# A change to a kernel

A Trainium2 kernel in Tile. Each change is traced through the code before it is run; then its result is given, and at the end why.

## The inputs

From the reference program:

~~~python
D_MODEL = 1024
BATCH = 1
SEQ = 256
DEPTH = 2
CHUNK = 64
D_MIX = D_MODEL
CONV_GROUPS = 8
CONV_GROUP_DIM = 64
W_CONV = CONV_GROUPS * CONV_GROUP_DIM
CONV_K = 3
LRU_HEADS = 8
LRU_HEAD_DIM = 64
W_LRU = LRU_HEADS * LRU_HEAD_DIM
LRU_CONV_K = 4
RG_C = 8.0
D_IN_TOT = 3 * W_CONV + 2 * W_LRU
D_FF = 3584
N_EXPERTS = 8
TOP_K = 2
N_DENSE = (DEPTH + 1) // 2
N_MOE = DEPTH // 2
EPS = 1e-6
kernel_name = "hybrid_shortconv_rglru_moe_trunk"
_drawn_inputs = setup_inputs
def setup_inputs(seed: int = 0) -> dict:
    key = jax.random.key(seed)
    ks = jax.random.split(key, 24)
    f32 = jnp.float32
    nrm = lambda k, shape, fan_in: jax.random.normal(k, shape, f32) * (fan_in ** -0.5)
    u = jax.random.uniform(ks[11], (DEPTH, W_LRU), f32, minval=0.9, maxval=0.999)
    a0 = u ** (1.0 / RG_C)
    lam = jnp.log(a0) - jnp.log1p(-a0)
    return {
        "x": jax.random.normal(ks[0], (BATCH, SEQ, D_MODEL), f32),
        "norm_mix": 1.0 + 0.02 * jax.random.normal(ks[1], (DEPTH, D_MODEL), f32),
        "norm_ffn": 1.0 + 0.02 * jax.random.normal(ks[2], (DEPTH, D_MODEL), f32),
        "norm_final": 1.0 + 0.02 * jax.random.normal(ks[3], (D_MODEL,), f32),
        "w_in": nrm(ks[4], (DEPTH, D_MODEL, D_IN_TOT), D_MODEL),
        "conv_w": nrm(ks[5], (DEPTH, CONV_K, W_CONV), CONV_K),
        "lru_conv_w": nrm(ks[6], (DEPTH, LRU_CONV_K, W_LRU), LRU_CONV_K),
        "lru_conv_b": 0.02 * jax.random.normal(ks[7], (DEPTH, W_LRU), f32),
        "lru_wa": nrm(ks[8], (DEPTH, LRU_HEADS, LRU_HEAD_DIM, LRU_HEAD_DIM), LRU_HEAD_DIM),
        "lru_ba": 0.02 * jax.random.normal(ks[9], (DEPTH, W_LRU), f32),
        "lru_wx": nrm(ks[10], (DEPTH, LRU_HEADS, LRU_HEAD_DIM, LRU_HEAD_DIM), LRU_HEAD_DIM),
        "lru_bx": 0.02 * jax.random.normal(ks[12], (DEPTH, W_LRU), f32),
        "lru_lambda": lam,
        "w_out": nrm(ks[13], (DEPTH, D_MIX, D_MODEL), D_MIX),
        "ffn_w_gate": nrm(ks[14], (N_DENSE, D_MODEL, D_FF), D_MODEL),
        "ffn_w_up": nrm(ks[15], (N_DENSE, D_MODEL, D_FF), D_MODEL),
        "ffn_w_down": nrm(ks[16], (N_DENSE, D_FF, D_MODEL), D_FF),
        "w_router": nrm(ks[17], (N_MOE, D_MODEL, N_EXPERTS), D_MODEL),
        "moe_w_gate": nrm(ks[18], (N_MOE, N_EXPERTS, D_MODEL, D_FF), D_MODEL),
        "moe_w_up": nrm(ks[19], (N_MOE, N_EXPERTS, D_MODEL, D_FF), D_MODEL),
        "moe_w_down": nrm(ks[20], (N_MOE, N_EXPERTS, D_FF, D_MODEL), D_FF),
    }
def setup_inputs(seed=0):
    import zlib
    import numpy as np
    out = dict(_drawn_inputs(seed))
    spreads = {}
    factors = {'norm_final': 8.996, 'lru_ba': 26.99, 'lru_bx': 8.0}
    for name, (base, spread) in spreads.items():
        noise = np.random.default_rng([zlib.crc32(name.encode()), seed]).standard_normal(out[name].shape)
        drawn = base * np.exp(spread * noise) if base else spread * noise
        out[name] = __import__('jax').numpy.asarray(drawn.astype(out[name].dtype))
    for name, factor in factors.items():
        out[name] = (out[name] * factor).astype(out[name].dtype)
    return out
~~~

## The kernel

This version passes the check below. Parts that the changes do not touch are left out, as marked.

~~~python
from contextlib import ExitStack
import concourse.bass as bass
import concourse.tile as tile
from concourse import mybir
from concourse._compat import with_exitstack
F32 = mybir.dt.float32
F16 = mybir.dt.float16
I32 = mybir.dt.int32
AF = mybir.ActivationFunctionType
OP = mybir.AluOpType
PSUM = bass.MemoryType.PSUM
P = 128
T = 256
D = 1024
KD = D // P
NE = 8
NG = 14
CAP = 80
EPS = 1e-6
SX = 16.0
SY = 4.0
SW = 256.0
IN_SCALE = 1.0 / (SX * SW)
OUT_SCALE = 1.0 / (SY * SW)
RAW = 11
PAIRS = 5
SPLIT = 9
MOE = 28 + 3 * NG
SPARE = (("gw", "ig"), ("a", "th"), ("cs", "r"))
LEAD = (7.0, 3.0)
FIRST_SPARE = MOE + 9 + RAW
TOGETHER = FIRST_SPARE + len(SPARE)
_SMALL = {}
_n = 0
for _name, _w in (("nm", 16), ("nf", 16), ("nl", 8), ("cw", 24), ("lw", 32), ("lb", 8), ("ba", 8),
                  ("bx", 8), ("lam", 8), ("wr", 64)):
    _SMALL[_name] = (_n, _n + _w)
    _n += _w
NSMALL = _n
NORMS = 40
@with_exitstack
def trunk(ctx: ExitStack, tc: tile.TileContext, x, w, we, small, gates, last, out):
    nc = tc.nc
    V, S, PE, G = nc.vector, nc.scalar, nc.tensor, nc.gpsimd
    const = ctx.enter_context(tc.tile_pool(name="const", bufs=1))
    rawp = ctx.enter_context(tc.tile_pool(name="rawp", bufs=PAIRS))
    spl = ctx.enter_context(tc.tile_pool(name="spl", bufs=SPLIT))
    wk = ctx.enter_context(tc.tile_pool(name="wk", bufs=1))
    pp = ctx.enter_context(tc.tile_pool(name="pp", bufs=4, space=PSUM))
    def t4(n, shape=(P, 4, T), dt=F32, **kw):
        return wk.tile(list(shape), dt, name=n, tag=n, **kw)
    def mm(shape=(P, 2, T), dt=F32):
        return pp.tile(list(shape), dt, name="mm", tag="mm", bufs=4)
    def acc(shape=(P, 2, T), dt=F32):
        return pp.tile(list(shape), dt, name="acc", tag="acc", bufs=4)
    xT = t4("xT", (P, KD, T))
    for k in range(0, KD, 2):
        nc.sync.dma_start(xT[:, k:k + 2], x[:, k:k + 2])
    sm = const.tile([P, NSMALL], F32, name="sm")
    nc.sync.dma_start(sm[:, :NORMS], small[:, :NORMS])
    par = {n: sm[:, a:b] for n, (a, b) in _SMALL.items()}
    raw, parts = {}, {}
    state = {"loaded": 0, "split": 0, "experts": False}
    NT = MOE + 3 * NG * NE
    def load(upto):
        while state["loaded"] < min(upto, NT, NT if state["experts"] else FIRST_SPARE):
            i = state["loaded"]
            at = i - FIRST_SPARE
            if 0 <= at < len(SPARE):
                raw[i] = [(slice(j * 1024, (j + 1) * 1024), t4(n, (P, 1024))) for j, n in enumerate(SPARE[at])]
            else:
                t = space(i)
                raw[i] = [(sl, t[:, sl]) for sl in pieces(i)]
            if i >= TOGETHER and i + 1 < NT - 2:
                raw[i + 1] = [(slice(0, 2048), space(i + 1))]
                nc.sync.dma_start(state["pair"], we[(i - MOE + 1) // 2].rearrange("p h c -> p (h c)"))
                state["loaded"] += 2
                continue
            for sl, t in raw[i]:
                nc.sync.dma_start(t, (w[i] if i < MOE else we[(i - MOE + 1) // 2][:, (i - MOE + 1) % 2])[:, sl])
            state["loaded"] += 1
    def space(i):
        if i == MOE + 18:
            return state["half"][:, :2048]
        if i == MOE + 19:
            return t4("extra", (P, 2048))
        k = (i + (i >= TOGETHER)) % 2
        if k == 0:
            state["pair"] = rawp.tile([P, 4096], F32, name="raw")
        if i == MOE + 4:
            state["half"] = state["pair"]
        return state["pair"][:, k * 2048:(k + 1) * 2048]
    def pieces(i):
        n = 2 if i in (0, NT - 2, NT - 1) else 1
        return [slice(j * 2048 // n, (j + 1) * 2048 // n) for j in range(n)]
    def split_pieces(r, t, step=2048):
        for sl, src in r:
            n = sl.stop - sl.start
            for k in range(0, n, step):
                to = slice(sl.start + k, sl.start + min(k + step, n))
                yield t[:, 0, to], t[:, 1, to], src[:, k:min(k + step, n)]
    def heads(r, t, step=2048):
        for hi, _, src in split_pieces(r, t, step):
            S.activation(hi, src, AF.Copy, scale=SW)
    def tails(r, t, step=2048):
        for hi, lo, src in split_pieces(r, t, step):
            V.scalar_tensor_tensor(lo, src, SW, hi, op0=OP.mult, op1=OP.subtract)
    def split_tile(i, r):
        t = spl.tile([P, 2, 2048], F16, name="hl")
        for piece in split_pieces(r, t):
            hi, lo, src = piece
            S.activation(hi, src, AF.Copy, scale=SW)
            V.scalar_tensor_tensor(lo, src, SW, hi, op0=OP.mult, op1=OP.subtract)
        parts[i] = [t[:, 0], t[:, 1]]
    def whole(i):
        return i >= MOE and ((i - MOE) % 6 == 5 or i == FIRST_SPARE)
    def split(upto):
        while state["split"] < min(upto, NT):
            i = state["split"]
            load(i + 1)
            if whole(i):
                parts[i] = [t[:, k:k + D] for _, t in raw.pop(i) for k in range(0, t.shape[1], D)]
            else:
                split_tile(i, raw.pop(i))
            state["split"] += 1
            load(i + 1 + RAW)
    def gate_weights(l):
        t = t4("gw", (P, 2, 4, P))
        nc.sync.dma_start(t, gates[:, l])
        return t
    load(3)
    nc.sync.dma_start(sm[:, NORMS:], small[:, NORMS:])
    load(4)
    gw = {0: gate_weights(0)}
    load(RAW)
    jp = const.tile([P, P], I32, name="jp")
    G.iota(jp, pattern=[[1, P]], base=0, channel_multiplier=-1)
    identf = const.tile([P, P], F32, name="identf")
    V.tensor_scalar(identf, jp, 0.0, None, op0=OP.is_equal)
    onesf = const.tile([P, 1], F32, name="onesf")
    V.memset(onesf, 1.0)
    early = const.tile([P, 1], F32, name="early")
    S.activation(early, onesf, AF.Sqrt)
    nsp = const.tile([P, 8], F32, name="nsp")
    psp = const.tile([P, 8], F32, name="psp")
    lws = const.tile([P, 32], F32, name="lws")
    wrg = const.tile([P, KD, NE], F32, name="wrg")
    def constants():
        lam = par["lam"]
        lt = const.tile([P, 6, 8], F32, name="lt")
# ... lines 151 to 169 left out
    def squares(ssq, sqs):
        V.tensor_tensor(sqs[0], sqs[0], sqs[1], op=OP.add)
        V.tensor_tensor(sqs[0][:, 0:2], sqs[0][:, 0:2], sqs[0][:, 2:4], op=OP.add)
        V.tensor_tensor(ssq, sqs[0][:, 0], sqs[0][:, 1], op=OP.add)
    def rows(sqs):
        ms = acc((P, 2))
        for n, sq in enumerate(sqs):
            for c in range(2):
                PE.matmul(ms[:, c:c + 1], sq[:, c * P:(c + 1) * P], onesf, start=(n == 0 and c == 0),
                          stop=(n == len(sqs) - 1), skip_group_check=True)
        sd = wk.tile([P, 2], F32, name="sd", bufs=2)
        r = wk.tile([P, 2], F32, name="rn", bufs=2)
        V.tensor_scalar(sd, ms, 1.0 / (D * SX * SX), EPS / (SX * SX), op0=OP.mult, op1=OP.add)
        S.activation(sd, sd, AF.Sqrt)
        V.reciprocal(r, sd)
        return r, sd
    def spread(cols, o):
        for c in range(2):
            PE.transpose(o[:, c * P:(c + 1) * P], cols[:, c:c + 1].to_broadcast([P, P]), identf)
    def limited(sd):
        sdl = wk.tile([P, 2], F32, name="sdl", bufs=2)
        rl = wk.tile([P, 2], F32, name="rl", bufs=2)
        V.tensor_scalar(sdl, sd, 1.0 / (8.0 * SX), None, op0=OP.max)
        V.reciprocal(rl, sdl)
        o = mm((P, T))
        spread(rl, o)
        rs = wk.tile([P, T], F32, name="rs", bufs=2)
        S.activation(rs, o, AF.Copy)
        nrm["rs"], nrm["sdl"] = rs, sdl
    def chunk(h, k, gcol, scale):
        xs = wk.tile([P, T], F32, name="xs", bufs=2)
        V.scalar_tensor_tensor(xs, xT[:, k], gcol[:, k:k + 1], scale, op0=OP.mult, op1=OP.mult)
        S.activation(h[:, 0, k], xs, AF.Copy)
        V.tensor_tensor(h[:, 1, k], xs, h[:, 0, k], op=OP.subtract)
    def first_norm(gcol):
        sqs = [t4("uc"), t4("ge")]
        for k in range(KD):
            S.activation(sqs[k // 4][:, k % 4], xT[:, k], AF.Square)
            if k % 2:
                V.tensor_tensor(sqs[k // 4][:, k % 4], sqs[k // 4][:, k % 4 - 1], sqs[k // 4][:, k % 4], op=OP.add)
# ... lines 210 to 217 left out
    def residual(accs, gcol):
# ... lines 219 to 225 left out
        def sums():
            ssq = wk.tile([P, T], F32, name="ssq")
            squares(ssq, sqs)
            r, sd = rows([ssq])
            q = wk.tile([P, 2], F32, name="q", bufs=2)
            V.scalar_tensor_tensor(q, r, IN_SCALE, nrm["sdl"], op0=OP.mult, op1=OP.mult)
            got["q"], got["sd"] = q, sd
        def finish():
            o = acc((P, T))
            spread(got["q"], o)
            nrm["rr"] = wk.tile([P, T], F32, name="rr", bufs=2)
            S.activation(nrm["rr"], o, AF.Copy)
            return got["sd"]
        return h, sums, finish
    def both(row):
        return row[:, None, :].to_broadcast([P, 2, T])
    def mm3(o, wt, cols, a_hi, a_lo, start, stop):
        PE.matmul(o, wt[0][:, cols], a_hi, start=start, stop=False, skip_group_check=True)
        PE.matmul(o, wt[0][:, cols], a_lo, start=False, stop=False, skip_group_check=True)
        PE.matmul(o, wt[1][:, cols], a_hi, start=False, stop=stop, skip_group_check=True)
    pos = {"t": 0}
    def take(n=1):
        i = pos["t"]
        pos["t"] += n
        return list(range(i, i + n))
    def proj(h, look):
        (i,) = take()
        split(i + 1)
        wt = parts.pop(i)
        o = mm()
        for k in range(KD):
            for c in range(2):
                mm3(o[:, c], wt, slice(k * 256 + c * P, k * 256 + (c + 1) * P), h[:, 0, k], h[:, 1, k],
                    start=(k == 0 and c == 0), stop=(k == KD - 1))
        split(i + 1 + look)
        return o
    def mixer(l, h, sums, finish, later):
# ... lines 263 to 296 left out
        if rr is not None:
            rr2 = wk.tile([P, T], F32, name="rr2")
            V.tensor_tensor(rr2, rr, rr, op=OP.mult)
        cs = t4("cs")
        def c_gate(s):
            o = proj(h, 2)
            sl = slice(2 * s, 2 * s + 2)
            if rr is not None:
                V.tensor_tensor(cs[:, sl], o, both(rr2), op=OP.mult)
            else:
                S.activation(cs[:, sl], o, AF.Copy, scale=IN_SCALE * IN_SCALE)
# ... lines 308 to 330 left out
        yb = wk.tile([P, 2, 4, T], F16, name="yb", tag="ge")
# ... lines 332 to 347 left out
        yc = wk.tile([P, 2, 4, T], F16, name="yc", tag="cs")
# ... lines 349 to 356 left out
        for n, kk in enumerate((4, 6, 0, 2)):
# ... lines 358 to 363 left out
            for q, d in order:
                y, k = (yb, kk + q - 4) if kk >= 4 else (yc, kk + q)
                mm3(accs[d // 2][:, d % 2], wt, slice(q * D + d * P, q * D + (d + 1) * P), y[:, 0, k], y[:, 1, k],
                    start=(n == 0 and q == 0 and d % 2 == 0), stop=(n == 3 and q == 1))
            split(i + 3)
        return accs
    def gate_up(ig, iu, h, n, between=None):
        if isinstance(iu, int) and iu < MOE:
            split(iu + 1)
        wts = [parts.pop(ig), parts.pop(iu)]
        if 4 * n <= 512:
            banks = [mm((P, 2, 2, n))]
            o = [[banks[0][:, a, c] for c in range(2)] for a in range(2)]
            first = {(0, 0)}
        else:
            banks = [mm((P, 2, n)) for _ in range(2)]
            o = [[banks[c][:, a] for c in range(2)] for a in range(2)]
            first = {(0, 0), (0, 1)}
        for a in range(2):
            for k in range(KD):
                for c in range(2):
                    mm3(o[a][c], wts[a], slice(k * 256 + c * P, k * 256 + (c + 1) * P), h(0, k), h(1, k),
                        start=(k == 0 and (a, c) in first), stop=(k == KD - 1))
            if a == 0 and between is not None:
                between()
        return banks
    def hidden(banks, n, hd, rr=None, tags=("ssq", "rr2")):
        for b, bank in enumerate(banks):
            if rr is not None:
                gu = wk.tile([P, 2, T], F32, name="gu", tag=("uc", "ge")[b])
                V.tensor_tensor(gu, bank, both(rr), op=OP.mult)
                bank, scale, sg, hf = gu, 1.0, gu[:, 0], gu[:, 1]
            else:
                shape = list(bank.shape[:1]) + list(bank.shape[2:])
                scale = IN_SCALE
                sg, hf = [wk.tile(shape, F32, name=f"sg{i}", tag=t) for i, t in enumerate(tags)]
            S.activation(sg, bank[:, 0], AF.Silu, scale=scale)
            if hd.dtype == F32:
                V.scalar_tensor_tensor(hd, bank[:, 1], scale * SY * SW, sg, op0=OP.mult, op1=OP.mult)
                continue
            V.scalar_tensor_tensor(hf, bank[:, 1], scale * SY, sg, op0=OP.mult, op1=OP.mult)
            sl = slice(0, 2) if len(banks) == 1 else b
            S.activation(hd[:, 0, sl], hf, AF.Copy)
            V.tensor_tensor(hd[:, 1, sl], hf, hd[:, 0, sl], op=OP.subtract)
        return hd
    def ffn(l, h, sums, finish, later):
        hh = lambda part, k: h[:, part, k]
        accs = []
        def down(g, i, hd):
            split(i + 1)
            wt = parts.pop(i)
            if g == 0:
                accs.extend(acc() for _ in range(4))
            order = [(c, d) for c in range(2) for d in range(KD)]
            if g == NG - 1:
                order = [(c, d) for d in range(KD) for c in range(2)]
            for c, d in order:
                mm3(accs[d // 2][:, d % 2], wt, slice(c * D + d * P, c * D + (d + 1) * P), hd[:, 0, c], hd[:, 1, c],
                    start=(g == 0 and c == 0 and d % 2 == 0), stop=(g == NG - 1 and c == 1))
        def space(g):
            return wk.tile([P, 2, 2, T], F16, name="hd", tag=("cs", "a", "th")[g % 3])
        waiting = []
        for g in range(NG):
            ig, iu, idn = take(3)
            banks = gate_up(ig, iu, hh, T, finish if g == 1 else None)
            split(idn + 1 + 3)
            if g == 0:
                sums()
                held = (banks, idn)
                continue
            if g == 1:
                waiting.append((0, held[1], hidden(held[0], T, space(0), nrm["rr"])))
                later()
            hd = hidden(banks, T, space(g), nrm["rr"])
            waiting.append((g, idn, hd))
            if 0 < g < NG - 1:
                down(*waiting.pop(0))
        while waiting:
            down(*waiting.pop(0))
        return accs
    def moe(l, accs, extra_load):
        base = pos["t"]
        state["experts"] = True
        split(MOE + 8)
        load(FIRST_SPARE + len(SPARE))
        gcol = par["nf"][:, l * 8:(l + 1) * 8]
        B = lambda n, *s, dt=F32: wk.tile([P, *s], dt, name=n)
        half = D // 2
        def yts(c, q):
            return xT[:, 4 * q + c:4 * q + c + 3:2]
        hg = wk.tile([P, 2, 2, D], F16, name="hg", tag="h")
        lg, slot, sel = B("lg", 2, NE), B("slot", 2, NE), B("sel", 2, NE, dt=F16)
        rS = B("rS", 2)
        def another(i, step):
            t = spl.tile([P, 2, 2048], F16, name="hl")
            parts[i] = [t[:, 0], t[:, 1]]
            return list(split_pieces(raw.pop(i), t, step))
        def head(piece):
            S.activation(piece[0], piece[2], AF.Copy, scale=SW)
        def tail(piece):
            V.scalar_tensor_tensor(piece[1], piece[2], SW, piece[0], op0=OP.mult, op1=OP.subtract)
        def routing():
            for piece in another(MOE + 8, 1024):
                head(piece)
                tail(piece)
            ninth = another(MOE + 9, 1024)
            logit = mm((P, 2, NE))
            ssq = wk.tile([P, T], F32, name="ssq")
            xg = [t4("uc"), t4("ge")]
            sqs = {}
            def residual_chunk(d):
                V.scalar_tensor_tensor(xT[:, d], accs[d // 2][:, d % 2], OUT_SCALE, xT[:, d], op0=OP.mult, op1=OP.add)
                for c in range(2):
                    PE.matmul(logit[:, c], xT[:, d, c * P:(c + 1) * P], wrg[:, d], start=(d == 0 and c == 0),
                              stop=(d == KD - 1), skip_group_check=True)
            def square(d):
                sqs[d] = ssq if d == 0 else wk.tile([P, T], F32, name="sq", tag=("xs", "rs", "rr")[d % 3], bufs=2)
                S.activation(sqs[d], xT[:, d], AF.Square)
            def weighted(a, b):
                for d in range(a, b):
                    S.activation(xg[d // 4][:, d % 4], xT[:, d], AF.Copy, scale=gcol[:, d:d + 1])
            def add(d):
                V.tensor_tensor(ssq, ssq, sqs[d], op=OP.add)
            for p in range(4):
                for d in (2 * p, 2 * p + 1):
                    residual_chunk(d)
                for d in (2 * p, 2 * p + 1):
                    square(d)
                for d in (2 * p - 2, 2 * p - 1):
                    if d > 0:
                        add(d)
                if p < 2:
                    weighted(2 * p, 2 * p + 2)
            weighted(4, 8)
            for d in (6, 7):
                add(d)
            above, same = B("above", 2, NE, NE), B("same", 2, NE, NE)
            rk, sd = B("rk", 2, NE), wk.tile([P, 2], F32, name="sd", bufs=2)
            ms = acc((P, 2))
            for c in range(2):
                PE.matmul(ms[:, c:c + 1], ssq[:, c * P:(c + 1) * P], onesf, start=(c == 0), stop=True,
                          skip_group_check=True)
            V.tensor_copy(lg, logit)
# ... lines 507 to 518 left out
            def turn(q, c):
                tr = turned[q, c] = (acc if (q, c) == (1, 1) else mm)((P, half))
                for z in range(4):
                    PE.transpose(tr[:, z * P:(z + 1) * P], xg[q][:, z, c * P:(c + 1) * P], identf)
                S.activation(hg[:, c, 0, q * half:(q + 1) * half], tr, AF.Copy, scale=rS[:, c:c + 1])
            def rest(q, c):
                sl = slice(q * half, (q + 1) * half)
                V.scalar_tensor_tensor(hg[:, c, 1, sl], turned[q, c], rS[:, c:c + 1], hg[:, c, 0, sl], op0=OP.mult,
                                       op1=OP.subtract)
# ... lines 528 to 538 left out
            for q in range(2):
                gather_products(0, q)
                gather_parts(0, q)
            for c in range(2):
                rest(1, c)
            for q in range(2, 4):
                gather_products(0, q)
                gather_parts(0, q)
            for piece in ninth:
                head(piece)
                tail(piece)
            S.activation(B("warm", 1), identf[:, 0:1], AF.Silu)
            load(MOE + 10 + RAW + len(SPARE))
        lists, got, hes = {}, {}, {}
        def gather_lists(e):
            lists[e] = wk.tile([P, 2, CAP], F16, name="oh", tag="rs", bufs=2)
            for c in range(2):
                V.tensor_scalar(lists[e][:, c], iota1, slot[:, c, e:e + 1], None, op0=OP.is_equal)
            hes[e] = wk.tile([P, KD, 2, CAP], F16, name="he", tag=("uc", "ge")[e % 2])
        def gather_products(e, q):
            o = got[e, q] = mm((P, 2, 2, CAP))
            for z in range(2):
                k = 2 * q + z
                for part in range(2):
                    for c in range(2):
                        PE.matmul(o[:, z, part], hg[:, c, part, k * P:(k + 1) * P], lists[e][:, c],
                                  start=(z == 0 and part == 0 and c == 0), stop=(c == 1), skip_group_check=True)
        def gather_parts(e, q):
            S.activation(hes[e][:, 2 * q:2 * q + 2], got.pop((e, q)), AF.Copy)
        comb = B("comb", 2, NE)
        def softmax():
            mx, ex, sv = B("mx", 2), B("ex", 2, NE), B("sv", 2)
            V.tensor_reduce(mx, lg, axis=mybir.AxisListType.X, op=OP.max)
            V.tensor_tensor(ex, lg, mx[:, :, None].to_broadcast([P, 2, NE]), op=OP.subtract)
            for c in range(2):
                V.tensor_scalar(ex[:, c], ex[:, c], rS[:, c:c + 1], 1.0 / SX, op0=OP.mult, op1=OP.mult)
            S.activation(ex, ex, AF.Exp)
            V.tensor_tensor(ex, ex, sel, op=OP.mult)
            V.tensor_reduce(sv, ex, axis=mybir.AxisListType.X, op=OP.add)
            V.reciprocal(sv, sv)
            V.tensor_scalar(sv, sv, 1.0 / SY, None, op0=OP.mult)
            V.tensor_tensor(comb, ex, sv[:, :, None].to_broadcast([P, 2, NE]), op=OP.mult)
        most, mx1, mxi, each = B("most", NE), B("mx1", 1), B("mxi", 1, dt=I32), B("each", NE, dt=I32)
        def lengths():
            total = mm((P, NE))
            for c in range(2):
                PE.matmul(total, onesq, sel[:, c], start=(c == 0), stop=(c == 1))
            V.tensor_copy(most, total)
            V.tensor_reduce(mx1, most, axis=mybir.AxisListType.X, op=OP.max)
            V.tensor_copy(mxi, mx1)
            V.tensor_copy(each, most)
        def turn_back(q):
            o = mm((P, 2, T))
            for c in range(2):
                for z in range(2):
                    PE.transpose(o[:, c, z * P:(z + 1) * P], xT[:, 2 * q + z, c * P:(c + 1) * P], identf)
            S.activation(xT[:, 2 * q:2 * q + 2], o, AF.Copy)
        sgt, back = {}, {}
        def scatter_turn(e):
            back[e] = mm((CAP, T))
            for c in range(2):
                PE.matmul(back[e][:, c * P:(c + 1) * P], lists[e][:, c], identh, start=(c == 0), stop=(c == 1),
                          skip_group_check=True)
        def scatter_copy(e):
            sgt[e] = wk.tile([CAP, T], F16, name="sgt", tag="rr", bufs=2)
            S.activation(sgt[e], back.pop(e), AF.Copy)
        steps = [(e, g) for e in range(NE) for g in range(NG)]
        eaccs = {}
        def down(e, g, i, hd):
            wt = parts.pop(i)
            if g == 0:
                eaccs[e] = [acc((CAP, half)) for _ in range(2)]
            if whole(i):
                for c in range(2):
                    for q in range(2):
                        PE.matmul(eaccs[e][q], hd[:, c], wt[c][:, q * half:(q + 1) * half], start=(g == 0 and c == 0),
                                  stop=(g == NG - 1 and c == 1), skip_group_check=True)
                return
            for c in range(2):
                for part, wpart in ((0, 0), (0, 1), (1, 0)):
                    for q in range(2):
                        PE.matmul(eaccs[e][q], hd[:, part, c], wt[wpart][:, c * D + q * half:c * D + (q + 1) * half],
                                  start=(g == 0 and c == 0 and part == 0 and wpart == 0),
                                  stop=(g == NG - 1 and c == 1 and part == 1), skip_group_check=True)
        def evacuate(e):
            ye = wk.tile([CAP, 2, D], F16, name="ye", tag="r")
            for q in range(2):
                sl = slice(q * half, (q + 1) * half)
                S.activation(ye[:, 0, sl], eaccs[e][q], AF.Copy, scale=OUT_SCALE * SY)
                V.scalar_tensor_tensor(ye[:, 1, sl], eaccs[e][q], OUT_SCALE * SY, ye[:, 0, sl], op0=OP.mult,
                                       op1=OP.subtract)
            return ye
        def combine(e, ye, c=None):
            for c in range(2) if c is None else (c,):
                for q in range(2):
                    o = mm((P, half))
                    for part in range(2):
                        PE.matmul(o, sgt[e][:, c * P:(c + 1) * P], ye[:, part, q * half:(q + 1) * half],
                                  start=(part == 0), stop=(part == 1))
                    V.scalar_tensor_tensor(yts(c, q), o.rearrange("p (n t) -> p n t", n=2), comb[:, c, e:e + 1],
                                           yts(c, q), op0=OP.mult, op1=OP.add)
        todo = {"heads": MOE + 10, "tails": MOE + 10, "n": 9}
        halves = {}
        def next_heads():
            while todo["heads"] < NT and whole(todo["heads"]):
                i = todo["heads"]
                parts[i] = [t[:, k:k + D] for _, t in raw.pop(i) for k in range(0, t.shape[1], D)]
                todo["heads"] += 1
            i = todo["heads"]
            if i == NT:
                return
            todo["heads"] += 1
            t = spl.tile([P, 2, 2048], F16, name="hl")
            halves[i] = (raw.pop(i), t)
            heads(*halves[i])
            parts[i] = [t[:, 0], t[:, 1]]
        def next_tails():
            while todo["tails"] < NT and whole(todo["tails"]):
                todo["tails"] += 1
            i = todo["tails"]
            if i == NT:
                return
            todo["tails"] += 1
            todo["n"] += 1
            tails(*halves.pop(i))
            load(i + 1 + RAW + len(SPARE))
        def groups():
            ready = None
            for n, (e, g) in enumerate(steps):
                ig, iu, idn = take(3)
                he = hes[e]
                bank = gate_up(ig, iu, lambda part, k: he[:, k, part], CAP)[0]
                if ready is not None and n > 1:
                    combine(*ready, c=(g - 1))
                    if g == 2:
                        ready = None
                if g == 4:
                    scatter_turn(e)
                if n == 10:
                    lengths()
                if e == 0 and 10 <= g < 14:
                    turn_back(g - 10)
                if 8 <= g < 12 and e + 1 < NE:
                    gather_products(e + 1, g - 8)
                if n:
                    down(*before)
                used = sum(not whole(i) for i in range(MOE, iu + 1))
                lead = LEAD[0] + (LEAD[1] - LEAD[0]) * n / (len(steps) - 1)
                k = max(1 if n == 0 else 0, used + int(lead) - todo["n"])
                sg, hf = [wk.tile([P, 2, CAP], F32, name=f"sg{j}", tag=t) for j, t in enumerate(("ssq", "rr2"))]
                hd = wk.tile([P, 2, CAP] if whole(idn) else [P, 2, 2, CAP], F32 if whole(idn) else F16, name="hdm",
                             tag="xs", bufs=2)
                for j in range(k + 2):
                    if j < k:
                        next_heads()
                    if j == 0:
                        S.activation(sg, bank[:, 0], AF.Silu, scale=IN_SCALE)
                    if j < k:
                        next_tails()
                    if j == 0:
                        V.scalar_tensor_tensor(hd if whole(idn) else hf, bank[:, 1],
                                               IN_SCALE * SY * (SW if whole(idn) else 1.0), sg, op0=OP.mult,
                                               op1=OP.mult)
                    if j == 1 and not whole(idn):
                        S.activation(hd[:, 0], hf, AF.Copy)
                        V.tensor_tensor(hd[:, 1], hf, hd[:, 0], op=OP.subtract)
                if n and before[1] == NG - 1:
                    ready = (before[0], evacuate(before[0]))
                if g == 4:
                    scatter_copy(e)
                if n == 12:
                    softmax()
                if g == 7 and e + 1 < NE:
                    gather_lists(e + 1)
                if 8 <= g < 12 and e + 1 < NE:
                    gather_parts(e + 1, g - 8)
                if n == 13:
                    counts["longest"] = nc.values_load(mxi[0:1, 0:1], min_val=0, max_val=T)
                if e == NE - 1 and g == 0:
                    extra_load()
                before = (e, g, idn, hd)
            return before
        counts = {}
# ... lines 722 to 725 left out
        with tc.If(longest > CAP):
# ... lines 727 to 729 left out
            h = spl.tile([P, 2, KD, T], F16, name="hall", tag="hl")
            for c in range(2):
                for k in range(KD):
                    o = mm((P, 2, P))
                    for part in range(2):
                        PE.matmul(o[:, part], hg[:, c, part, k * P:(k + 1) * P], identh, start=(part == 0),
                                  stop=(part == 1), skip_group_check=True)
                    S.activation(h[:, :, k, c * P:(c + 1) * P], o, AF.Copy)
            hh = lambda part, k: h[:, part, k]
            def all_tokens(e):
                banks = gate_up(("spill", 0), ("spill", 1), hh, T)
                hd = hidden(banks, T, wk.tile([P, 2, 2, T], F16, name="hds", tag="gw"), tags=("uc", "ge"))
                wt = parts.pop(("spill", 2))
                for c in range(2):
                    for q in range(2):
                        o = mm((P, half))
                        for z in range(2):
                            for n, (part, wpart) in enumerate(((0, 0), (0, 1), (1, 0))):
                                PE.matmul(o, hd[:, part, z, c * P:(c + 1) * P],
                                          wt[wpart][:, z * D + q * half:z * D + (q + 1) * half],
                                          start=(z == 0 and n == 0), stop=(z == 1 and n == 2))
                        V.scalar_tensor_tensor(yts(c, q), o.rearrange("p (n t) -> p n t", n=2), over[:, c, e:e + 1],
                                               yts(c, q), op0=OP.mult, op1=OP.add)
            for e in range(NE):
                count = nc.values_load(each[0:1, e:e + 1], min_val=0, max_val=T)
                with tc.If(count > CAP):
                    with tc.For_i(0, NG // 2, 1) as pair:
                        for n in range(6):
                            r = rawp.tile([P, 4096], F32, name="raw")
                            at = pair * 3 + (e * NG * 3 // 2 + (n + 1) // 2)
                            nc.sync.dma_start(r[:, :2048], we[bass.ds(at, 1), :, (n + 1) % 2].rearrange("o p c -> (o p) c"))
                            split_tile(("spill", n % 3), [(slice(0, 2048), r[:, :2048])])
                            if n % 3 == 2:
                                all_tokens(e)
        ready = B("ready", 1)
        S.activation(ready, xT[:, 0, 0:1], AF.Square)
        S.activation(ready, ready, AF.Sqrt)
        down(*before)
        combine(NE - 1, evacuate(NE - 1))
        return yts
    def routing_constants():
        V.tensor_scalar(upto, jp, 0.0, None, op0=OP.is_ge)
        V.memset(onesq, 1.0)
        V.tensor_scalar(identh, jp, 0.0, None, op0=OP.is_equal)
        G.iota(earlier, pattern=[[1, NE], [-1, NE]], base=0, channel_multiplier=0, allow_small_or_imprecise_dtypes=True)
        V.tensor_scalar(earlier, earlier, 0.0, None, op0=OP.is_gt)
        G.iota(iota1, pattern=[[1, CAP]], base=1, channel_multiplier=0, allow_small_or_imprecise_dtypes=True)
    upto = const.tile([P, P], F16, name="upto")
    onesq = const.tile([P, P], F16, name="onesq")
    identh = const.tile([P, P], F16, name="identh")
    earlier = const.tile([P, NE, NE], F32, name="earlier")
    iota1 = const.tile([P, CAP], F32, name="iota1")
    late = {}
    def gl_load():
        late["gl"] = t4("cs", (P, D))
        nc.sync.dma_start(late["gl"], last.partition_broadcast(P))
    nm, nf = par["nm"], par["nf"]
    h, sd = first_norm(nm[:, 0:8])
    V.tensor_scalar(lws, par["lw"], IN_SCALE, None, op0=OP.mult)
    def later0(sd):
        constants()
        limited(sd)
    accs = mixer(0, h, None, lambda: sd, later0)
    h, sums, finish = residual(accs, nf[:, 0:8])
    def later1():
        routing_constants()
        limited(nrm["sd1"])
    def finish1():
        nrm["sd1"] = finish()
    gw[1] = gate_weights(1)
# ... lines 800 to 803 left out
    gl = late["gl"]
    half = D // 2
    fs = wk.tile([P, 2, 2], F32, name="fs")
    fr = wk.tile([P, 2], F32, name="fr")
    for c in range(2):
        for q in range(2):
            junk = t4(("a", "th")[q], (P, half))
            S.activation(junk.rearrange("p (n t) -> p n t", n=2), yts(c, q), AF.Square, accum_out=fs[:, c, q:q + 1])
        V.tensor_tensor(fr[:, c:c + 1], fs[:, c, 0:1], fs[:, c, 1:2], op=OP.add)
        V.tensor_scalar(fr[:, c:c + 1], fr[:, c:c + 1], 1.0 / D, EPS, op0=OP.mult, op1=OP.add)
        S.activation(fr[:, c:c + 1], fr[:, c:c + 1], AF.Sqrt)
        V.reciprocal(fr[:, c:c + 1], fr[:, c:c + 1])
        ot = t4(("uc", "ge")[c], (P, D))
        for q in range(2):
            sl = slice(q * half, (q + 1) * half)
            V.tensor_tensor(ot[:, sl].rearrange("p (n t) -> p n t", n=2), yts(c, q),
                            gl[:, sl].rearrange("p (n t) -> p n t", n=2), op=OP.mult)
        for q in range(2):
            sl = slice(q * half, (q + 1) * half)
            if q == 0:
                S.activation(ot[:, sl], ot[:, sl], AF.Copy, scale=fr[:, c:c + 1])
            else:
                V.tensor_scalar(ot[:, sl], ot[:, sl], fr[:, c:c + 1], None, op0=OP.mult)
            nc.sync.dma_start(out[c * P:(c + 1) * P, sl], ot[:, sl])
def _stream(np, inputs):
    f = lambda n: np.ascontiguousarray(inputs[n], dtype=None)
    w_in, w_out = f("w_in"), f("w_out")
    tiles = []
    def mix(l):
        a = w_in[l].reshape(KD, P, 5, 2, 256)[:, :, [3, 4, 0, 2, 1]]
        tiles.append(a.transpose(2, 3, 1, 0, 4).reshape(10, P, 2048))
        b = w_out[l].reshape(4, 2, P, D)[[2, 3, 0, 1]]
        tiles.append(b.transpose(0, 2, 1, 3).reshape(4, P, 2048))
    def swiglu(to, wg, wu, wd):
        n = wg.shape[0]
        a = [m.reshape(n, KD, P, NG, 256).transpose(0, 3, 2, 1, 4).reshape(n, NG, 1, P, 2048) for m in (wg, wu)]
        a.append(wd.reshape(n, NG, 2, P, D).transpose(0, 1, 3, 2, 4).reshape(n, NG, 1, P, 2048))
        to.append(np.concatenate(a, axis=2).reshape(n * NG * 3, P, 2048))
    mix(0)
    swiglu(tiles, f("ffn_w_gate"), f("ffn_w_up"), f("ffn_w_down"))
# ... lines 844 to 848 left out
    return np.concatenate(tiles, axis=0), experts.reshape(-1, 2, P, 2048).transpose(0, 2, 1, 3)
# ... lines 850 to 864 left out
    w, we = _stream(np, inputs)
    return {"x": x, "w": w, "we": we, "small": small, "gates": gates, "last": a("norm_final")}
def kernel(**inputs):
# ... lines 868 to 872 left out
    for name, v in _layout(np, inputs).items():
        v = np.ascontiguousarray(v)
        arrays[f"in_{name}"] = v
        args.append(nc.dram_tensor(f"in_{name}", v.shape, mybir.dt.from_np(v.dtype), kind="ExternalInput").ap())
    args.append(nc.dram_tensor("out_0", (T, D), F32, kind="ExternalOutput").ap())
# ... lines 878 to 882 left out
~~~

## The check

Each version is built for the chip and then run in the instruction-level simulator with its race detector on. The run must end, and the outputs must be finite and agree with the reference within bounds. A version can fail by a data race, a semaphore race, a deadlock, NaN or inf, wrong values, a read of memory that it has not written, or a refusal by the build. The simulator fills memory that was never written with NaN and refuses most reads of bytes that still belong to an earlier tile. Tile gives a tile its slot at its first write; tiles of one tag take their slots in the order in which the code first writes them, while other ready work may be reordered; a deadlock over slots is found when the kernel is built.

## Change 1, to the kernel above

~~~diff
--- before.py
+++ after.py
@@ -29,7 +29,7 @@
 SPARE = (("gw", "ig"), ("a", "th"), ("cs", "r"))
 LEAD = (7.0, 3.0)
 FIRST_SPARE = MOE + 9 + RAW
-TOGETHER = FIRST_SPARE + len(SPARE)
+TOGETHER = MOE + 59
 _SMALL = {}
 _n = 0
 for _name, _w in (("nm", 16), ("nf", 16), ("nl", 8), ("cw", 24), ("lw", 32), ("lb", 8), ("ba", 8),
@@ -43,7 +43,6 @@
     nc = tc.nc
     V, S, PE, G = nc.vector, nc.scalar, nc.tensor, nc.gpsimd
     const = ctx.enter_context(tc.tile_pool(name="const", bufs=1))
-    rawp = ctx.enter_context(tc.tile_pool(name="rawp", bufs=PAIRS))
     spl = ctx.enter_context(tc.tile_pool(name="spl", bufs=SPLIT))
     wk = ctx.enter_context(tc.tile_pool(name="wk", bufs=1))
     pp = ctx.enter_context(tc.tile_pool(name="pp", bufs=4, space=PSUM))
@@ -62,34 +61,47 @@
     raw, parts = {}, {}
     state = {"loaded": 0, "split": 0, "experts": False}
     NT = MOE + 3 * NG * NE
+    spaces = [(wk.tile([P, 4096], F32, name=f"raw{j}"), h) for j in range(PAIRS) for h in range(2)]
+    spaces.append((wk.tile([P, 2048], F32, name="raw"), 0))
+    taken = {}
+    def space(i):
+        mate = taken.get(i - 1)
+        better = [s for s in spaces if mate and s[0] is mate[0]] if (i - MOE) % 2 == 0 else             [(t, h) for t, h in spaces if (t, 1 - h) in spaces]
+        t, h = taken[i] = (better or spaces)[0]
+        spaces.remove((t, h))
+        return t[:, h * 2048:(h + 1) * 2048]
+    def pairs():
+        return [t for t, h in spaces if h == 0 and (t, 1) in spaces]
+    def release(i):
+        if i in taken:
+            spaces.append(taken.pop(i))
+    def source(i):
+        return w[i] if i < MOE else we[(i - MOE + 1) // 2][:, (i - MOE + 1) % 2]
     def load(upto):
         while state["loaded"] < min(upto, NT, NT if state["experts"] else FIRST_SPARE):
             i = state["loaded"]
             at = i - FIRST_SPARE
             if 0 <= at < len(SPARE):
                 raw[i] = [(slice(j * 1024, (j + 1) * 1024), t4(n, (P, 1024))) for j, n in enumerate(SPARE[at])]
+            elif i >= TOGETHER and (i - MOE) % 2 and i + 1 < NT - 2 and (pairs() or len(raw) > 3):
+                if not pairs():
+                    return
+                t = pairs()[0]
+                for h in range(2):
+                    taken[i + h] = (t, h)
+                    spaces.remove((t, h))
+                    raw[i + h] = [(slice(0, 2048), t[:, h * 2048:(h + 1) * 2048])]
+                nc.sync.dma_start(t, we[(i - MOE + 1) // 2].rearrange("p h c -> p (h c)"))
+                state["loaded"] += 2
+                continue
+            elif not spaces:
+                return
             else:
                 t = space(i)
                 raw[i] = [(sl, t[:, sl]) for sl in pieces(i)]
-            if i >= TOGETHER and i + 1 < NT - 2:
-                raw[i + 1] = [(slice(0, 2048), space(i + 1))]
-                nc.sync.dma_start(state["pair"], we[(i - MOE + 1) // 2].rearrange("p h c -> p (h c)"))
-                state["loaded"] += 2
-                continue
             for sl, t in raw[i]:
-                nc.sync.dma_start(t, (w[i] if i < MOE else we[(i - MOE + 1) // 2][:, (i - MOE + 1) % 2])[:, sl])
+                nc.sync.dma_start(t, source(i)[:, sl])
             state["loaded"] += 1
-    def space(i):
-        if i == MOE + 18:
-            return state["half"][:, :2048]
-        if i == MOE + 19:
-            return t4("extra", (P, 2048))
-        k = (i + (i >= TOGETHER)) % 2
-        if k == 0:
-            state["pair"] = rawp.tile([P, 4096], F32, name="raw")
-        if i == MOE + 4:
-            state["half"] = state["pair"]
-        return state["pair"][:, k * 2048:(k + 1) * 2048]
     def pieces(i):
         n = 2 if i in (0, NT - 2, NT - 1) else 1
         return [slice(j * 2048 // n, (j + 1) * 2048 // n) for j in range(n)]
@@ -122,6 +134,7 @@
                 parts[i] = [t[:, k:k + D] for _, t in raw.pop(i) for k in range(0, t.shape[1], D)]
             else:
                 split_tile(i, raw.pop(i))
+                release(i)
             state["split"] += 1
             load(i + 1 + RAW)
     def gate_weights(l):
@@ -442,7 +455,6 @@
             down(*waiting.pop(0))
         return accs
     def moe(l, accs, extra_load):
-        base = pos["t"]
         state["experts"] = True
         split(MOE + 8)
         load(FIRST_SPARE + len(SPARE))
@@ -466,6 +478,7 @@
             for piece in another(MOE + 8, 1024):
                 head(piece)
                 tail(piece)
+            release(MOE + 8)
             ninth = another(MOE + 9, 1024)
             logit = mm((P, 2, NE))
             ssq = wk.tile([P, T], F32, name="ssq")
@@ -481,7 +494,7 @@
                 S.activation(sqs[d], xT[:, d], AF.Square)
             def weighted(a, b):
                 for d in range(a, b):
-                    S.activation(xg[d // 4][:, d % 4], xT[:, d], AF.Copy, scale=gcol[:, d:d + 1])
+                    G.tensor_scalar(xg[d // 4][:, d % 4], xT[:, d], gcol[:, d:d + 1], None, op0=OP.mult)
             def add(d):
                 V.tensor_tensor(ssq, ssq, sqs[d], op=OP.add)
             for p in range(4):
@@ -492,9 +505,9 @@
                 for d in (2 * p - 2, 2 * p - 1):
                     if d > 0:
                         add(d)
-                if p < 2:
-                    weighted(2 * p, 2 * p + 2)
-            weighted(4, 8)
+                weighted(2 * p, 2 * p + 2)
+                if p > 1:
+                    head(ninth[p - 2])
             for d in (6, 7):
                 add(d)
             above, same = B("above", 2, NE, NE), B("same", 2, NE, NE)
@@ -545,10 +558,10 @@
                 gather_products(0, q)
                 gather_parts(0, q)
             for piece in ninth:
-                head(piece)
                 tail(piece)
+            release(MOE + 9)
             S.activation(B("warm", 1), identf[:, 0:1], AF.Silu)
-            load(MOE + 10 + RAW + len(SPARE))
+            load(NT)
         lists, got, hes = {}, {}, {}
         def gather_lists(e):
             lists[e] = wk.tile([P, 2, CAP], F16, name="oh", tag="rs", bufs=2)
@@ -605,6 +618,11 @@
         steps = [(e, g) for e in range(NE) for g in range(NG)]
         eaccs = {}
         def down(e, g, i, hd):
+            products(e, g, i, hd)
+            if whole(i):
+                release(i)
+                load(NT)
+        def products(e, g, i, hd):
             wt = parts.pop(i)
             if g == 0:
                 eaccs[e] = [acc((CAP, half)) for _ in range(2)]
@@ -661,7 +679,8 @@
             todo["tails"] += 1
             todo["n"] += 1
             tails(*halves.pop(i))
-            load(i + 1 + RAW + len(SPARE))
+            release(i)
+            load(NT)
         def groups():
             ready = None
             for n, (e, g) in enumerate(steps):
@@ -688,17 +707,28 @@
                 sg, hf = [wk.tile([P, 2, CAP], F32, name=f"sg{j}", tag=t) for j, t in enumerate(("ssq", "rr2"))]
                 hd = wk.tile([P, 2, CAP] if whole(idn) else [P, 2, 2, CAP], F32 if whole(idn) else F16, name="hdm",
                              tag="xs", bufs=2)
+                if n == 0:
+                    tenth = another(todo["heads"], 1024)
+                    for piece in tenth:
+                        head(piece)
                 for j in range(k + 2):
-                    if j < k:
+                    if j < k and n:
                         next_heads()
                     if j == 0:
                         S.activation(sg, bank[:, 0], AF.Silu, scale=IN_SCALE)
-                    if j < k:
+                    if j < k and n:
                         next_tails()
+                    elif j < k:
+                        tail(tenth[0])
                     if j == 0:
                         V.scalar_tensor_tensor(hd if whole(idn) else hf, bank[:, 1],
                                                IN_SCALE * SY * (SW if whole(idn) else 1.0), sg, op0=OP.mult,
                                                op1=OP.mult)
+                    if j == 0 and n == 0:
+                        tail(tenth[1])
+                        release(todo["tails"])
+                        todo.update(heads=todo["heads"] + 1, tails=todo["tails"] + 1, n=todo["n"] + 1)
+                        load(NT)
                     if j == 1 and not whole(idn):
                         S.activation(hd[:, 0], hf, AF.Copy)
                         V.tensor_tensor(hd[:, 1], hf, hd[:, 0], op=OP.subtract)
@@ -750,15 +780,16 @@
                                           start=(z == 0 and n == 0), stop=(z == 1 and n == 2))
                         V.scalar_tensor_tensor(yts(c, q), o.rearrange("p (n t) -> p n t", n=2), over[:, c, e:e + 1],
                                                yts(c, q), op0=OP.mult, op1=OP.add)
+            spill = [t[:, h * 2048:(h + 1) * 2048] for t, h in spaces[:3]]
             for e in range(NE):
                 count = nc.values_load(each[0:1, e:e + 1], min_val=0, max_val=T)
                 with tc.If(count > CAP):
                     with tc.For_i(0, NG // 2, 1) as pair:
                         for n in range(6):
-                            r = rawp.tile([P, 4096], F32, name="raw")
+                            r = spill[n % 3]
                             at = pair * 3 + (e * NG * 3 // 2 + (n + 1) // 2)
-                            nc.sync.dma_start(r[:, :2048], we[bass.ds(at, 1), :, (n + 1) % 2].rearrange("o p c -> (o p) c"))
-                            split_tile(("spill", n % 3), [(slice(0, 2048), r[:, :2048])])
+                            nc.sync.dma_start(r, we[bass.ds(at, 1), :, (n + 1) % 2].rearrange("o p c -> (o p) c"))
+                            split_tile(("spill", n % 3), [(slice(0, 2048), r)])
                             if n % 3 == 2:
                                 all_tokens(e)
         ready = B("ready", 1)
~~~

### Trace

1. The hunks, in order.
 - `TOGETHER` moves from 93 to `MOE + 59` = 129.
 - The pool `rawp` is dropped.
 - `spaces` becomes eleven half-slots: five wk tiles `raw0`..`raw4` of [P,4096] and one `raw` of [P,2048]. `space`, `pairs`, `release`, `source` and a new `load` manage them.
 - `split` gains `release(i)`. `base` goes.
 - `routing` gains `release(MOE + 8)`. `weighted` moves from S to G and runs for every p. Heads of tile 79 move to p = 2, 3. Then `release(MOE + 9)` and `load(NT)`.
 - `down` wraps `products` and frees whole tiles. `next_tails` frees and loads.
 - Trip n = 0 handles tile 80 by `another`.
 - The spill path uses three slices from `spaces`.

2. Constants: MOE = 70, FIRST_SPARE = 90, NT = 406. Whole tiles are 75, 81, 87, 90, 93, 99 and so on by sixes. Space: five 16 KiB slots plus the 8 KiB `extra` were 88 KiB; five 16 KiB tiles plus the 8 KiB `raw` are also 88 KiB. No growth. The names `raw0`..`raw4`, `raw` collide with no printed wk tag.

3. Opening loads. i=0: no mate, so `spaces[0]` = (raw0,0). i=1 is odd and takes the first complete pair, (raw1,0); i=2 finds mate raw1 and takes (raw1,1). Tiles 3..8 fill raw2..raw4. i=9 takes (raw0,1), i=10 takes (raw,0). The slice for (raw,0) is 0:2048, inside its tile. Eleven tiles fill eleven places, which equals RAW.

4. Dense phase. Each `split` pops raw[i], writes the split, releases one place, and `load(i + 1 + RAW)` loads one tile. The new DMA follows the reads of the same bytes in program order, so the tracked WAR dependency makes it wait for S and V. The tile object is never reallocated, so no slot wait is involved.

5. Can a wanted tile be missing when `raw.pop(i)` runs, given that `load` may now return early? The last dense call is `split(72)`, so 83 tiles are loaded. `split(78)`: 72, 73 and 74 free one place each (loaded 86); 75 is whole and stays taken, so `load(87)` meets `elif not spaces: return`; 76 brings 86, 77 brings 87. Held: 75 and 78..87, eleven. `load(93)` returns at 88. Routing needs 78 and 79, both present.

6. Spares. After `release(78)` and `release(79)`, `load(NT)` loads 88 and 89, then 90, 91, 92 into gw/ig, a/th, cs/r, and stops at 93. Could the later first write of those tags cross another tile? The next printed holders are `ye` (tag r) at expert 1, `gl_load` (cs) at expert 7, `hds` (gw) in the spill, and `junk` (a, th) after `moe`, all after 90..92 are consumed. Earlier holders (gate weights, the ffn `hd` tiles) have their last reads issued before. In the old code the spares held these slots throughout routing. The tag order is unchanged.

7. Trips through `groups`.
 - n=0: used 2, lead 7, todo n 9, so k = max(1,0) = 1. Tile 80 (offset 10, not whole) has two 1024 pieces; both heads, both tails, then release, counters 81/81/10, and 93 loads. `next_heads` and `next_tails` are skipped by `and n`; with k = 1 no second piece of work is lost. `parts[80]` is set by `another`.
 - n=1: used 5, lead 6, k = 1: 81 goes to parts as whole, 82 is split, 94 loads.
 - n=2: `down` of 75 releases it, 95 loads; k = 2: 83, 84, loads 96, 97. Held: 81, 85..89, 93..97, again eleven.
 - n=3: k = 3: 85, 86, 88 (87 whole), loads 98..100.
 - n=4: 81 freed, 101; 89 frees, 102; 91 is a spare and `release` is a no-op. 
 - n=5: k = 3: 92, 94, 95; loads 103, 104.
 Every pop finds its tile about ten ahead.

8. Middle, from 129. One free half: `pairs()` is empty and `len(raw) > 3`, so `load` returns. Can waiting for a pair starve `next_heads`? At most about three whole tiles are held between head and `down`. When raw falls to three or fewer, the branch condition is false, and a single place is used instead. Even from raw = 4, a whole plus a normal head leaves two, and the tail right after releases and loads. Raw cannot empty at these rates. A single load of an odd i makes the next i even, which also takes the single branch, so parity recovers.

9. Paired addressing: i = 129 gives `(i - MOE + 1) // 2` = 30, halves 0 and 1 for 129 and 130, the same as `source` gives. The last pair is 401/402, since 403 fails `i + 1 < NT - 2`. 403, 404, 405 are single; 404 and 405 come in two pieces. Whole 405 gives two 1024-column parts, as `products` wants. `next_heads` ends at NT.

10. The freed whole tiles: `release(i)` follows `products`, whose matmuls read wt. The refilling DMA therefore waits for PE. With no slot, no cycle arises: each dependency points back in program order, including the sync queue.

11. Heads of 79 at p = 2: its `hl` slot is ninth back. The preceding eight are 78, 77, 76, 74, 73, 72, 71, 70, so the slot is tile 69's. Its readers are the last output matmuls of `mixer(1, ...)`, queued on PE before any logit matmul and waiting on nothing from this S instruction. Tile 80 takes 70's slot, free after `gate_up` of n = 0, which precedes the heads; the Silu that follows cannot block that matmul. No cycle.

12. `G.tensor_scalar` reads xT and gcol, writes xg: all SBUF F32. The Trainium skill's GPSIMD page forbids PSUM to that engine, and none is touched. Writers of xT (V) and readers of xg (PE transposes) are other engines, ordered by the tracked dependencies. All eight chunks are still written once (p = 0..3), before `turn`. The product matches the former Copy with a scale.

13. Spill: `spaces[:3]` is taken after groups; only 405 can still be held as a whole, and it is not in `spaces`. The three slices are distinct, each written by DMA before `split_tile` reads it; reuse at n + 3 is a tracked WAR, and the loop back edge is a barrier. `down(*before)` later reads 405's untouched bytes, and its `load(NT)` finds nothing left.

14. `base` has no printed use. The left-out parts of routing and of the lines before `tc.If` cannot be read, so nothing rests on them. Tuple membership compares tiles, with identity deciding equal ones; nothing printed makes this ambiguous.

15. Forecast: no fault survived. The riskiest new access is a DMA refilling a half-slot still read by a whole expert's matmuls; `release(i)` after `products` closes it. The remaining doubt is an early return of `load` leaving a KeyError late on, which `len(raw) > 3` closes. A pass is expected.

Verdict before the run: it passes the check (chance of passing: 85 in 100).

### Result

The version deadlocked.

~~~text
DeadlockException: Deadlock detected!
Tile raw0_75 (needed by I-87, InstDMACopy from kernel.py::103) is waiting for a slot of tag 'raw0' (without tag= or offset=, a tile's tag is its name) of pool 'wk' (bufs=1); all of that tag's slots are held by raw0_74.
Tile raw1_77 (needed by I-90, InstDMACopy from kernel.py::103) is waiting for a slot of tag 'raw1' (without tag= or offset=, a tile's tag is its name) of pool 'wk' (bufs=1); all of that tag's slots are held by raw1_76.
Tile raw2_79 (needed by I-94, InstDMACopy from kernel.py::103) is waiting for a slot of tag 'raw2' (without tag= or offset=, a tile's tag is its name) of pool 'wk' (bufs=1); all of that tag's slots are held by raw2_78.
Tile raw3_81 (needed by I-96, InstDMACopy from kernel.py::103) is waiting for a slot of tag 'raw3' (without tag= or offset=, a tile's tag is its name) of pool 'wk' (bufs=1); all of that tag's slots are held by raw3_80.
Tile raw4_83 (needed by I-98, InstDMACopy from kernel.py::103) is waiting for a slot of tag 'raw4' (without tag= or offset=, a tile's tag is its name) of pool 'wk' (bufs=1); all of that tag's slots are held by raw4_82.
Tile gw_1110 (needed by I-1111, InstDMACopy from kernel.py::142) is waiting for a slot of tag 'gw' (without tag= or offset=, a tile's tag is its name) of pool 'wk' (bufs=1); all of that tag's slots are held by gw_91.
If the tiles on a line above must be live at the same time, raise bufs= for their tag or give some of them another tag.
  line 909, in kernel: with tile.TileContext(nc) as tc:
~~~

## Trying a fix

The message pairs raw0_75 waiting (for I-87) with raw0_74 holding tag `raw0`, bufs=1, and so on up to raw4_83 and raw4_82: two tiles per name. In `spaces = [(wk.tile([P, 4096], F32, name=f"raw{j}"), h) for j in range(PAIRS) for h in range(2)]` the call stands in the element, so it runs for every h: ten calls for five slots. Tile 0 writes raw0_74 and tile 1 writes raw0_75. Releasing a place only returns it to the list, and later loads use raw0_74 again, so its slot never comes free. gw_1110, the second gate load, is likely stuck behind these. One object per j must carry both halves; `pairs` and the mate test need the same. The separate `raw` tile is created once, and no other printed line repeats the slip.

~~~diff
--- before.py
+++ after.py
@@ -62,5 +62,5 @@
     state = {"loaded": 0, "split": 0, "experts": False}
     NT = MOE + 3 * NG * NE
-    spaces = [(wk.tile([P, 4096], F32, name=f"raw{j}"), h) for j in range(PAIRS) for h in range(2)]
+    spaces = [(t, h) for t in [wk.tile([P, 4096], F32, name=f"raw{j}") for j in range(PAIRS)] for h in range(2)]
     spaces.append((wk.tile([P, 2048], F32, name="raw"), 0))
     taken = {}
~~~

Five calls now fill five slots, each tile serving both halves, so no tile waits for its twin. Space stays at five times 16 KiB plus 8 KiB, 88 KiB as before the change. The new risk is that pairing now really takes effect from tile 129: an early return of `load` might leave a tile missing, or the later loading of the spares might meet a left-out holder. The `len(raw) > 3` test and the counts speak against the first, so a pass is likely. Chance of passing: 84 in 100.

The patched version passed the check.

The run confirms that one tile per name removes the deadlock, and the late spares and pair copies did no harm in it; the patched version was not run on a chip. The patch cures the fault, adds no order and gives up nothing of the change. Creating the five tiles in a plain loop before `spaces` would serve too. Reuse by later loads does not alone close a cycle; the first writes of `hl` tiles do.

## Why change 1 failed

The rule comes from Tile: a tile takes its slot at its first write and gives it back only after all its accessors. After `release(0)`, `load` puts weight tile 11 into the object that held tile 0, so the split of tile 11 is one more accessor of it. The `hl` tile of that split is first written only after the one of weight tile 1, whose split reads the copy that waits for the slot. Neither can go first.

Before the change, `space` called `rawp.tile` once per pair, cut both halves from that one object by `k`, and had `bufs=PAIRS`.

On a chip. The build stops while the instructions are being ordered, so no program exists and nothing reaches a chip.

The trace in hindsight. Step 1 went wrong first, with "five wk tiles `raw0`..`raw4`", and step 2 repeats it: "five 16 KiB tiles plus the 8 KiB `raw`". It took the names for the tiles and did not count the calls. The byte total still holds, because two tiles of a tag share one slot.

Step 3 inherits the error. In the failing version tile 1 does not take "the first complete pair, (raw1,0)": `(t, 1 - h) in spaces` is false for every entry, so it takes the second tile named `raw0`. The places given for tiles 2, 3 and 9 are wrong too: tiles 2 and 3 take the two tiles named `raw1`, and tile 9 takes the second one named `raw4`. Tiles 0 and 10 go where the step says. Step 4's "no slot wait is involved" is false, and so is the absence of cycles claimed in step 10. Steps 8 and 9 reason about pairs, but in that version `pairs()` is always empty; their reasoning applies to the patched version, which passed. Step 14 came close, asking how tuples compare tiles, without asking whether two entries hold one tile. Step 15's "no fault survived" falls with these steps.

Running the comprehension for `j = 0` by hand gives two tiles of one tag that the list keeps in use together, against `bufs=1`.

To carry over. When a change replaces per-use pool tiles by tiles kept in a list, count how often the `tile()` call itself runs per tag. Compare the number of those tiles that stay in use together with that tag's `bufs`, and check that entries meant to be two halves of one buffer hold the same object.
